# A change to a kernel

A Trainium2 kernel in raw Bass. Each change is traced through the code before it is run; then its result is given, and at the end why.

## The inputs

From the reference program:

~~~python
D_MODEL = 1024
BATCH = 1
SEQ = 256
DEPTH = 1
GRID_W = 64
D_MIX = D_MODEL
D_CONV = D_MIX // 2
D_ATTN = D_MIX - D_CONV
HEAD_DIM = 64
N_HEADS = D_ATTN // HEAD_DIM
CONV_WIDTH = 31
NA_ROWS = 8
NA_COLS = 16
D_FF = -(-8 * D_MODEL // (3 * 256)) * 256
D_IN = 2 * D_CONV + 3 * D_ATTN
EPS = 1e-6
DEPTH_2 = 2
CHUNK = 64
ATTN_WIDTH = D_MODEL // 2
ATTN_HEADS = ATTN_WIDTH // HEAD_DIM
ROPE_DIM = HEAD_DIM // 4
ROPE_THETA = 500000.0
IDX_HEADS = 4
IDX_DIM = 64
IDX_SCALE = (IDX_DIM ** -0.5) * (IDX_HEADS ** -0.5)
TOPK_MAX = 256
QBLOCK = 64
CONV_WIDTH_2 = D_MODEL // 2
CONV_GROUPS = 8
CONV_K = 3
N_BRANCH = 2
MLP_HIDDEN = 4 * D_MODEL
PROJ_SIZES = (ATTN_WIDTH, ATTN_WIDTH, ATTN_WIDTH, IDX_HEADS * IDX_DIM, IDX_DIM, IDX_HEADS,
              CONV_WIDTH_2, CONV_WIDTH_2, CONV_WIDTH_2, N_BRANCH * D_MODEL)
IN_COLS = sum(PROJ_SIZES)
_drawn_inputs = setup_inputs
def setup_inputs(seed=0):
    out = dict(first_inputs(seed))
    for name, value in second_inputs(seed + 1).items():
        if name != "x":
            out[name + "_2"] = value
    return out
def setup_inputs(seed=0):
    import zlib
    import numpy as np
    out = dict(_drawn_inputs(seed))
    spreads = {}
    factors = {'q_norm_g': 5.871,
     'k_norm_g': 7.095,
     'conv_ln_g': 2.86,
     'conv_ln_b': 3.057,
     'norm_final_2': 23.686,
     'rpb': 7.03,
     'norm2_g': 4.217,
     'norm_mix_2': 3.178,
     'norm_mlp_2': 9.408}
    for name, (base, spread) in spreads.items():
        noise = np.random.default_rng([zlib.crc32(name.encode()), seed]).standard_normal(out[name].shape)
        drawn = base * np.exp(spread * noise) if base else spread * noise
        out[name] = __import__('jax').numpy.asarray(drawn.astype(out[name].dtype))
    for name, factor in factors.items():
        out[name] = (out[name] * factor).astype(out[name].dtype)
    return out
~~~

## The kernel

This version passes the check below. Parts that the changes do not touch are left out, as marked.

~~~python
from contextlib import ExitStack, contextmanager
import numpy as np
import concourse.bass as bass
from concourse import mybir
F32 = mybir.dt.float32
F32R = mybir.dt.float32r
ALU = mybir.AluOpType
ACT = mybir.ActivationFunctionType
AX_X = mybir.AxisListType.X
P = 128
D = 1024
T = 256
NT = T // P
KD = D // P
HEADS, DH = 8, 64
DA = HEADS * DH
KA = DA // P
GRID_W, NA_ROWS, NA_COLS = 64, 8, 16
GRID_ROWS = T // GRID_W
TAPS = 31
# ... lines 21 to 38 left out
COLS = 256
UNIT = 2048
# ... lines 41 to 54 left out
G_N1, G_N2, G_DWB, G_LNG, G_LNB, G_QG, G_KG, G_LAYER = 0, 8, 16, 20, 24, 28, 29, 30
LG_MIX, LG_MLP, LG_CONV, LG_N = 0, 8, 16, 28
G_N = G_LAYER + LAYERS * LG_N
# ... lines 58 to 63 left out
SHIFTS = 4
SHIFT_CH = P // SHIFTS
TAP_SETS = (TAPS + SHIFTS - 1) // SHIFTS
SHIFTED = SHIFTS * (TAP_SETS - 1) + T
GROUPS = KA * SHIFTS
HALF_GROUPS = GROUPS // 2
DVE_SETS = 4
# ... lines 71 to 74 left out
class Unit:
# ... lines 76 to 79 left out
    def upto(self, back=0):
        return self.st - back + 1 + RING * self.turns
class Chain:
    def __init__(self, eng, sem):
        self.eng, self.sem, self.n, self.run = eng, sem, 0, 0
# ... lines 85 to 99 left out
def build(nc, d):
# ... lines 101 to 115 left out
    with ExitStack() as ctx:
        def sb(name, shape, dt=F32):
            return ctx.enter_context(nc.sbuf_tensor(name, shape, dt))
        def sem(name):
            return ctx.enter_context(nc.semaphore(name))
# ... lines 121 to 125 left out
        uhl = sb("uhl", [P, KD, 2 * T], F32R)
# ... lines 127 to 131 left out
        vtok = sb("vtok", [P, NT, DA])
        qT = sb("qT", [P, KA, T])
        kT = sb("kT", [P, KA, T])
# ... lines 135 to 139 left out
        ident = sb("ident", [P, P])
        ones = sb("ones", [P, P])
        grow = sb("grow", [P, P])
        krow = sb("krow", [TAP_SETS * GROUPS, P])
        gcol = sb("gcol", [P, G_N])
        kx = sb("kx", [P, TAP_SETS * GROUPS])
# ... lines 146 to 156 left out
        rnb = sb("rnb", [P, T])
# ... lines 158 to 166 left out
        uhi, ulo = uhl[:, :, 0:T], uhl[:, :, T:2 * T]
# ... lines 168 to 184 left out
        crow = qtok[0:DVE_SETS * SHIFTS * KA, 0, 0:P]
        rq = itmp[:, 2, 0:16]
        kcol = itmp[:, 1, 0:DVE_SETS * SHIFTS * KA]
        kst = [v.rearrange("p a b -> p (a b)").rearrange("p (g r m) -> p g r m", g=TAP_SETS, r=2)
# ... lines 189 to 191 left out
        acc = [ctx.enter_context(nc.psum_tensor(f"acc{i}", [P, 512], F32)) for i in range(4)]
        wide = [ctx.enter_context(nc.psum_tensor(f"wide{i}", [P, 2, 512], F32)) for i in range(2)]
        col = [wide[i // 2][:, i % 2, :] for i in range(4)]
        S_BANK, T_BANK, O_BANK = (acc[0], acc[1]), acc[2], acc[3]
        MU, VAR, CONV_BANK = col[1], col[2], (acc[2], acc[3], col[2], col[0])
        landed = [sem(f"landed{i}") for i in range(RING)]
        w_hi = sem("w_hi")
# ... lines 199 to 204 stand in the diff
        par_in = sem("par_in")
        rope_in = sem("rope_in")
        skew_in = sem("skew_in")
        shift_out = sem("shift_out")
        bias_in = sem("bias_in")
        gfin_in = sem("gfin_in")
        out_done = sem("out_done")
# ... lines 212 to 216 left out
        x_new = sem("x_new")
        sq_done = sem("sq_done")
        sd_done = sem("sd_done")
        u_ps = sem("u_ps")
        u_hi = sem("u_hi")
        u_lo = sem("u_lo")
        evac = sem("evac")
        fevac = sem("fevac")
# ... lines 225 to 229 left out
        glu = sem("glu")
# ... lines 231 to 247 left out
        kx_ps = sem("kx_ps")
        kx_sb = sem("kx_sb")
        conv_dve = sem("conv_dve")
        kst_ok = sem("kst_ok")
        sig = sem("sig")
        shift_in = sem("shift_in")
# ... lines 254 to 292 left out
        def whi_v(u, n=COLS):
            return whi[:, u.buf, :].rearrange("p (k n) -> p k n", n=n)
        def wlo_v(u, n=COLS):
            return wlo[:, u.buf, :].rearrange("p (k n) -> p k n", n=n)
# ... lines 297 to 300 left out
        def a_unit(j, turns=0):
            return Unit(j, turns)
        def l_unit(l, j, turns=0):
            return Unit(A_UNITS + j, L_UNITS // RING * l + turns)
        def rotate(eng, link, v, nh, tmp):
            x1, x2 = v[:, :, :, 0:ROPE_HALF], v[:, :, :, ROPE_HALF:2 * ROPE_HALF]
            cos = rope[:, :, 0:ROPE_HALF].unsqueeze(2).broadcast_to([P, NT, nh, ROPE_HALF])
            sin = rope[:, :, ROPE_HALF:2 * ROPE_HALF].unsqueeze(2).broadcast_to([P, NT, nh, ROPE_HALF])
            x1c, x2s, x2c, x1s = (tmp[:, r, 0:NT * nh * ROPE_HALF].rearrange("p (t h r) -> p t h r", t=NT, h=nh)
                                  for r in range(4))
            eng.tensor_tensor(x1c, x1, cos, ALU.mult)
            eng.tensor_tensor(x2s, x2, sin, ALU.mult)
            eng.tensor_tensor(x2c, x2, cos, ALU.mult)
            link(eng.tensor_tensor(x1s, x1, sin, ALU.mult))
            eng.tensor_tensor(x1, x1c, x2s, ALU.subtract)
            return eng.tensor_tensor(x2, x2c, x1s, ALU.add)
        def quarter_count(k, i):
            return 4 * k + i - 3
        def turned(k, i, c):
            return 8 * k + 2 * i + c // 2 + 1
        def quarter_bank(i, c, layer):
# ... lines 322 to 327 stand in the diff
            return chunk_count(k, 1 + 2 * (f // 4), f % 4)
        def bias(t, h):
            first = bias_run[:, h, (GRID_ROWS - 2 - 2 * t) * RPB_COLS:(GRID_ROWS - 2 - 2 * t) * RPB_COLS + 1]
            return bass.AP(tensor=first.tensor, offset=first.offset, ap=[first.ap[0], [RPB_COLS, GRID_ROWS], [1, GRID_W]])
        def mid(buf, s):
            return buf[:, 2 * s:2 * s + 2, :]
        def first_block(a):
            return isinstance(a, int) and a == 0
# ... lines 336 to 338 left out
        def t_bank(a, h):
            return (acc[2], col[3])[h % 2] if first_block(a) else T_BANK
# ... lines 341 to 344 left out
        def _(sp):
            def load(u, src, size=UNIT, free=...):
                free = u if free is ... else free
                if free is not None and not (isinstance(u.turns, int) and u.st < RING):
                    sp.wait_ge(w_lo, free.upto(RING))
                dst = raw[:, u.slot, 0:size].rearrange("p (k n) -> p k n", n=src.shape[-1])
                sp.dma_start(dst, src).then_inc(landed[u.slot], 16)
            for h in range(2):
                cs = slice(h * 512, h * 512 + 512)
                sp.dma_start(x[:, :, cs], d["x"][0].rearrange("(t p) n -> p t n", p=P)[:, :, cs]).then_inc(x_in[h], 16)
            first = w_in[:, :, A_COLS[0]:A_COLS[0] + COLS]
            into = raw[:, 0, :].rearrange("p (k n) -> p k n", n=COLS)
            sp.dma_start(into[:, 0:KD // 2, :], first[:, 0:KD // 2, :]).then_inc(half_in, 16)
            sp.dma_start(into[:, KD // 2:KD, :], first[:, KD // 2:KD, :]).then_inc(landed[0], 16)
            def shift_store(half):
                sp.wait_ge(glu, half + 1)
# ... lines 361 to 363 left out
            def shift(half):
# ... lines 365 to 367 left out
                for s in range(SHIFTS):
                    for c in range(2):
                        src = bass.AP(tensor=d["skew"].tensor, offset=scratch[half].offset + c * half_cu + s,
                                      ap=[[rows_cu, SHIFT_CH], [SHIFT_CH * rows_cu, SHIFTS], [1, SHIFTED]])
                        sp.dma_start(shifted[SHIFT_CH * s:SHIFT_CH * s + SHIFT_CH, SHIFTS * c:SHIFTS * c + SHIFTS, :], src)\
                            .then_inc(shift_in, 16)
# ... lines 374 to 376 left out
            for j in range(1, A_OUT):
# ... lines 378 to 382 left out
                if j == 1:
                    for s in range(SHIFTS):
                        n = (TAPS - s + SHIFTS - 1) // SHIFTS
                        sp.dma_start(krow[0:GROUPS * n, SHIFT_CH * s:SHIFT_CH * s + SHIFT_CH], taps_of(s, n)).then_inc(taps_in, 16)
                    sp.dma_start(crow, d["params"][G_N:G_N + DVE_SETS * SHIFTS * KA, :]).then_inc(taps_in, 16)
# ... lines 388 to 440 left out
            sp.wait_ge(w_lo, A_UNITS + LAYERS * L_UNITS - 2)
            sp.dma_start(gfin, d["norm_final_2"].partition_broadcast(P)).then_inc(gfin_in, 16)
            for t in range(NT):
                for h, ready in ((1, fin), (0, fin_act)):
                    sp.wait_ge(ready, t + 1)
                    cs = slice(h * 512, h * 512 + 512)
                    sp.dma_start(d["out"][0, t * P:(t + 1) * P, cs], xnt[:, t, cs]).then_inc(out_done, 16)
            sp.wait_ge(out_done, 2 * 16 * NT)
        @block.tensor
        def _(pe):
            def mm3(out, l_hi, l_lo, r_hi, r_lo, start, stop):
                pe.matmul(out, l_hi, r_hi, start=start, stop=False)
                pe.matmul(out, l_hi, r_lo, start=False, stop=False)
                return pe.matmul(out, l_lo, r_hi, start=False, stop=stop)
            def token_half(u, h, banks, n=DA, k=None, between=None):
                wh, wl = (w[:, u.buf, 0:KD // 2 * n].rearrange("p (k n) -> p k n", n=n) for w in (whi, wlo))
                pe.wait_ge(w_hi, u.upto())
                for t in range(NT):
                    for f in range(4):
                        tok = slice(t * P, t * P + P)
                        if k is not None:
                            pe.wait_ge(u_lo, chunk_count(k, 2 * h + t, f))
# ... lines 463 to 466 left out
                pe.wait_ge(w_lo, u.upto())
                for t in range(NT):
                    for f in range(4):
                        mm = pe.matmul(banks[t][:, 0:n], uhi[:, 4 * h + f, t * P:t * P + P], wl[:, f, :],
                                       start=False, stop=h == 1 and f == 3)
                mm.then_inc(used, 1)
            def col_features(u, bank, hi_in, lo_in, kc=KD, between=None):
                for c in range(COLS // P):
                    for k in range(kc):
                        cs = slice(c * P, c * P + P)
                        mm = mm3(bank[:, c * T:c * T + T], whi_v(u)[:, k, cs], wlo_v(u)[:, k, cs],
                                 hi_in[:, k, :], lo_in[:, k, :], k == 0, k == kc - 1)
                    if c == 0 and between:
                        between()
                mm.then_inc(used, 1)
            def wide_high(u, n, c, f):
                pe.matmul(col[2 * n + c][:], whi_v(u)[:, f, c * P:c * P + P], uhl[:, f, :], start=f == 0, stop=False)
            def wide_low(u, n):
                pe.wait_ge(w_lo, u.upto())
                for c in range(COLS // P):
                    for f in range(KD):
                        mm = pe.matmul(col[2 * n + c][:, 0:T], wlo_v(u)[:, f, c * P:c * P + P], uhl[:, f, 0:T],
                                       start=False, stop=f == KD - 1)
                mm.then_inc(used, 1)
            def wide_features(u, n, between=None):
                pe.wait_ge(w_hi, u.upto())
                for c in range(COLS // P):
                    for f in range(KD):
                        wide_high(u, n, c, f)
                    if c == 0 and between:
                        between()
                wide_low(u, n)
            def wide_features_after(k, u, n):
                pe.wait_ge(w_hi, u.upto())
                for h in range(2):
                    for c in range(COLS // P):
                        for f in range(4 * h, 4 * h + 4):
                            if c == 0:
                                pe.wait_ge(u_lo, feature_count(k, f))
                            wide_high(u, n, c, f)
# ... lines 507 to 525 stand in the diff
                    if h == 1 and between:
                        between()
                    for c in range(2):
                        tok = slice(t * P, t * P + P)
                        cs = slice(h * 512, h * 512 + 512)
                        mm = mm3(acc[2 * t + h][:], hi_in[:, c, tok], lo_in[:, c, tok],
                                 whi_v(u, D)[:, c, cs], wlo_v(u, D)[:, c, cs], start and c == 0, stop and c == 1)
                return mm
            def rows(u, hi_in, lo_in, start, stop):
                rows_half(u, 0, hi_in, lo_in, start, stop)
# ... lines 536 to 545 stand in the diff
                        pe.wait_ge(u_lo, chunk_count(k, i - 2, 3))
                    tr = pe.transpose(quarter_bank(i, c, layer), x[:, t, f * P:f * P + P], ident[:])
                    if c % 2:
                        tr.then_inc(u_ps, 1)
            def last_rows(parts, k=None, ready=None, layer=False):
                for i, (t, h) in enumerate(QUARTERS):
                    tok, cs = slice(t * P, t * P + P), slice(h * 512, h * 512 + 512)
                    for n, (u, hi_in, lo_in) in enumerate(parts):
                        if i == 0 and ready:
                            ready(n)
                        for c in range(2):
                            mm = mm3(acc[2 * t + h][:], hi_in[:, c, tok], lo_in[:, c, tok],
                                     whi_v(u, D)[:, c, cs], wlo_v(u, D)[:, c, cs], False, n == len(parts) - 1 and c == 1)
                        if i == 3:
                            mm.then_inc(used, 1)
                    if i < 3:
                        mm.then_inc(acc_ok, 1)
                    if k is not None and i in (1, 2):
                        turn_quarter(k, i - 1, layer)
                if k is not None:
                    turn_quarter(k, 2, layer)
            def spread_rn(bank, count):
                pe.wait_ge(diag_ok, count)
                for t in range(NT):
                    mm = pe.matmul(bank[:, t * P:t * P + P], ones[:], diag[:, t, :], start=True, stop=True)
                mm.then_inc(rb_ps, 1)
            def keep_warm(n, bank=col[0]):
                for _ in range(n):
                    pe.matmul(bank[:], zeros[:, 0:P], zeros[:], start=True, stop=True)
            def parameter_transposes():
                pe.wait_ge(par_in, 16)
# ... lines 577 to 585 stand in the diff
                    for c in range(2):
                        for t in range(NT):
                            f = 2 * b + c
                            tr = pe.transpose(bank[:, c * T + t * P:c * T + t * P + P], tok[:, t, f * P:f * P + P], ident[:])
                    tr.then_inc(qk_ps, 1)
            def score_pair(a, p):
                pe.wait_ge(qk_T, 4 * a + 4)
                if p >= 1:
                    pe.wait_ge(s_max, HEADS * a + 2 * p)
                for t in range(NT):
                    n = keys(a, t)
                    for e in range(2):
                        off = DH * e
                        mm = pe.matmul(S_BANK[e][:, t * T:t * T + n], qT[off:off + DH, p, t * P:t * P + P],
                                       kT[off:off + DH, p, 0:n], start=True, stop=not first_block(a))
                        if t == NT - 1 and not first_block(a):
                            mm.then_inc(s_ps, 1)
                    for e in range(2 if first_block(a) else 0):
                        mm = pe.matmul(S_BANK[e][:, t * T:t * T + n], ident16[:], wmask[:].rearrange("p r c -> p (r c)"),
                                       start=False, stop=True)
                        if t == NT - 1:
                            mm.then_inc(s_ps, 1)
            def turn_probs(a, h):
# ... lines 609 to 614 left out
                for kt in range(NT):
                    for t in range(NT):
                        if kt * P >= keys(a, t):
                            continue
                        tr = pe.transpose(t_bank(a, h)[:, kt * T + t * P:kt * T + t * P + P],
                                          expo[h % 4][:, t, kt * P:kt * P + P], ident[:])
                tr.then_inc(p_ps, 1)
            def value_pair(a, p):
# ... lines 623 to 625 left out
                for kt in range(NT):
                    t0 = 0 if kt * P < keys(a, 0) else P
                    for e in range(2):
                        off, h = DH * e, 2 * p + e
                        mm = pe.matmul(O_BANK[off:off + DH, t0:T], vtok[:, kt, h * DH:h * DH + DH],
                                       prob[:, e, kt * T + t0:kt * T + T], start=kt == 0, stop=kt == NT - 1)
                        if kt == NT - 1:
                            mm.then_inc(o_ps, 1)
# ... lines 634 to 646 stand in the diff
            def convolve(c):
                first = DVE_SETS if c < 2 else 0
                for g in range(first, TAP_SETS):
                    for q in range(SHIFTS):
                        mm = pe.matmul(CONV_BANK[c][SHIFT_CH * q:SHIFT_CH * q + SHIFT_CH, 0:T], kst[2 * (c % 2) + q // 2][:, g, q % 2, :],
                                       shifted[:, SHIFTS * (c % 2) + q, SHIFTS * g:SHIFTS * g + T], start=g == first, stop=g == TAP_SETS - 1)
# ... lines 653 to 662 stand in the diff
                    pe.wait_ge(kx_sb, 2)
# ... lines 664 to 690 stand in the diff
            for p in range(HEADS // 2):
                if p + 1 < HEADS // 2:
                    score_pair(0, p + 1)
                pe.wait_ge(evac, A_TOKENS - 1 if p == 0 else A_TOKENS)
                if p == 0:
                    pe.wait_ge(kst_ok, 2)
                    pe.wait_ge(shift_in, 2 * 16 * 2 * SHIFTS)
                else:
                    value_pair(0, p - 1)
                if p < 2:
                    convolve(2 + p)
                    turn_probs(0, 2 * p)
                elif p == 2:
                    pe.wait_ge(conv_sb, KA)
                    for c in range(KA):
                        mm = pe.matmul(MU[:, 0:T], ones[:], y[:, c, :], start=c == 0, stop=c == KA - 1)
                    mm.then_inc(ln_mu, 1)
                    turn_probs(0, 2 * p)
                turn_probs(0, 2 * p + 1)
                if p == 2:
                    pe.wait_ge(w_lo, a_unit(A_OUT).upto())
# ... lines 712 to 715 left out
            for c in range(KA):
                mm = pe.matmul(VAR[:, 0:T], ones[:], lnsq[:, c, :], start=c == 0, stop=c == KA - 1)
            mm.then_inc(ln_var, 1)
            value_pair(0, HEADS // 2 - 1)
            first_rows(1, lambda: pe.wait_ge(o_lo, HEADS // 2)).then_inc(used, 1)
            u, r = a_unit(A_OUT + 1), A_OUT_ROWS[1]
            pe.wait_ge(w_lo, u.upto())
            rows(u, mhi[:, 2 * r:2 * r + 2, :], mlo[:, 2 * r:2 * r + 2, :], False, False)
            def conv_rows(i):
                pe.wait_ge(w_lo, a_unit(A_OUT + 2 + i).upto())
# ... lines 726 to 731 left out
            def ff_block(q, turns, start):
# ... lines 733 to 739 left out
                pe.wait_ge(w_lo, down.upto())
# ... lines 741 to 747 left out
            pe.wait_ge(w_lo, a_unit(A_UNITS - 1).upto())
            pe.wait_ge(ff_lo, FF_BLOCKS)
            last_rows([(a_unit(A_UNITS - 1), mid(mhi, 0), mid(mlo, 0))], 2, layer=True)
            for l in range(LAYERS):
                k = 2 + 2 * l
                for j in range(L_CONV):
# ... lines 754 to 756 left out
                    if j >= 10:
                        pe.wait_ge(fevac, A_FEATURES + L_FEAT * l + j - 9)
# ... lines 759 to 767 left out
                    if j == 3:
# ... lines 769 to 773 left out
                        for t in range(NT):
                            tr = pe.transpose(acc[1][:, t * P:t * P + P], iktok[:, t, :], ident[:])
                        tr.then_inc(idx_ps, 1)
                    if j == 4:
                        pe.wait_ge(idx_T, 2 * l + 2)
                        pe.wait_ge(rb_sb, 3 + l)
                        for h in range(IDX_HEADS):
                            off = 64 * (h % 2)
                            for t in range(NT):
                                mm = pe.matmul(acc[h][:, t * T:t * T + T], iqT[off:off + 64, h // 2, t * P:t * P + P],
# ... lines 784 to 839 left out
                pe.wait_ge(w_lo, l_unit(l, L_UNITS - 1).upto())
# ... lines 841 to 844 left out
        def _(act):
            chain = Chain(act, act_chain)
            def split(u, size=UNIT):
                act.wait_ge(landed[u.slot], u.landed)
                if not (isinstance(u.turns, int) and u.st < SPLIT):
                    act.wait_ge(used, u.upto(SPLIT))
                act.activation(whi[:, u.buf, 0:size], raw[:, u.slot, 0:size], ACT.Copy).then_inc(w_hi, 1)
            def raw_hi(k, gain, at, middle=None, layer=False):
                for i, (t, h) in enumerate(QUARTERS):
                    if i == 2 and middle:
                        middle()
                    for c in range(4):
                        f = 4 * h + c
                        if c % 2 == 0:
                            act.wait_ge(u_ps, turned(k, i, c))
                        act.activation(uhi[:, f, t * P:t * P + P], quarter_bank(i, c, layer), ACT.Copy,
                                       scale=gain[:, at + f:at + f + 1]).then_inc(u_hi, 1)
            def squares(k):
                if isinstance(k, int) and k == 0:
                    for h in range(2):
                        act.wait_ge(x_in[h], 16)
                else:
                    act.wait_ge(x_new, quarter_count(k, 3))
# ... lines 868 to 870 left out
            def deviations(k):
                act.wait_ge(sq_done, NT * k + NT)
                act.activation(sd[:, 0:NT], ss[:, 0:NT], ACT.Sqrt, bias=eps[:, 0:1], scale=1.0 / D).then_inc(sd_done, 1)
            def spread_rn(bank, count):
                act.wait_ge(rb_ps, count)
                act.activation(rnb[:], bank[:, 0:T], ACT.Copy).then_inc(rb_sb, 1)
# ... lines 877 to 881 left out
            def copy_probs(a, h):
# ... lines 883 to 885 left out
                if first_block(a):
                    act.activation(prob[:, h % 2, :], t_bank(a, h)[:], ACT.Copy).then_inc(p_T, 1)
                else:
                    act.activation(prob[:, h % 2, 0:T], T_BANK[:, 0:T], ACT.Copy)
                    act.activation(prob[:, h % 2, T + P:2 * T], T_BANK[:, T + P:2 * T], ACT.Copy).then_inc(p_T, 1)
            def o_split(a, p):
                act.wait_ge(o_ps, HEADS * a + 2 * p + 2)
                act.activation(mhi[:, KA + p, :], O_BANK[:, 0:T], ACT.Copy).then_inc(o_hi, 1)
            def evacuate_tokens(u, n, dst):
                act.wait_ge(used, u.upto())
                for t in range(NT):
                    out = act.activation(dst[:, t, :], col[2 * (n % 2) + t][:], ACT.Copy, scale=rn[:, t:t + 1])
                out.then_inc(evac, 1)
            def copy_turned(a, n, dst, gain=1.0):
                for b in range(2):
                    act.wait_ge(qk_ps, 4 * a + 2 * n + b + 1)
                    act.activation(dst[:, 2 * b:2 * b + 2, :], acc[2 * n + b][:].rearrange("p (c t) -> p c t", c=2),
                                   ACT.Copy, scale=gain).then_inc(qk_T, 1)
            act.dma_start(grow[0:G_N, :], d["params"][0:G_N, :]).then_inc(par_in, 16)
            def parameters():
                act.wait_ge(par_ps, 1)
                act.activation(gcol[:], col[0][:, 0:G_N], ACT.Copy).then_inc(par_sb, 1)
                act.activation(qg[:], col[0][:, G_QG:G_QG + 1], ACT.Copy, scale=SCALE).then_inc(par_sb, 1)
                act.wait_ge(par_sb, 2)
            def split_half(h):
# ... lines 911 to 922 stand in the diff
            for j in range(A_OUT):
                u = a_unit(j)
                n = (j - 6) // 2
                if j == 6 or j == 8:
# ... lines 927 to 948 stand in the diff
                    if j == 5:
                        act.wait_ge(diag_ok, 1)
                    if j == 9:
                        act.wait_ge(glu, 2)
                    evacuate_tokens(u, j // 2, (qtok, ktok, vtok)[j // 2 - 2])
            exps(0, 1)
            split(a_unit(A_OUT + 2))
# ... lines 956 to 978 left out
            for c in range(KA):
                act.wait_ge(ln_y, c + 1)
                act.activation(lne[:, c, :], y[:, c, :], ACT.Sigmoid, bias=gcol[:, G_LNB + c:G_LNB + c + 1],
                               scale=gcol[:, G_LNG + c:G_LNG + c + 1]).then_inc(ln_e, 1)
            split(a_unit(A_OUT + 3))
            for p in range(2):
                act.wait_ge(c_ok, p + 1)
                act.activation(mhi[:, 2 * p:2 * p + 2, :], y[:, 2 * p:2 * p + 2, :], ACT.Copy).then_inc(c_hi, 1)
# ... lines 987 to 993 left out
            def gate_low(q, gate):
                act.wait_ge(used, gate.upto())
                act.activation(ff_e[q].rearrange("p (c t) -> p c t", c=2), wide[0][:, :, T:2 * T], ACT.Copy).then_inc(ff_b, 1)
# ... lines 997 to 999 left out
            def up_low(q, up):
                act.wait_ge(used, up.upto())
                act.activation(ff_e[1 - q].rearrange("p (c t) -> p c t", c=2), wide[1][:, :, T:2 * T], ACT.Copy).then_inc(ff_c, 1)
            def ff_split(h, s, count):
                act.wait_ge(ff_ok, count)
                act.activation(mid(mhi, s), h.rearrange("p (c t) -> p c t", c=2), ACT.Copy).then_inc(ff_hi, 1)
# ... lines 1006 to 1132 left out
        def _(dve):
# ... lines 1134 to 1139 left out
            def residual(k, i, unit, scaled):
# ... lines 1141 to 1146 left out
                if scaled:
                    add = dve.scalar_tensor_tensor(xq, acc[2 * t + h][:], rn[:, t:t + 1], xq, ALU.mult, ALU.add)
                else:
                    add = dve.tensor_tensor(xq, acc[2 * t + h][:], xq, ALU.add)
                add.then_inc(x_new, 1)
            def raw_norm(k, gain, at, unit, scaled, middle=None, layer=False):
                def lo(i):
                    t, h = QUARTERS[i]
                    tok = slice(t * P, t * P + P)
                    for c in range(4):
                        f = 4 * h + c
                        if c % 2 == 0:
                            dve.wait_ge(u_hi, chunk_count(k, i, c + 1))
                        dve.scalar_tensor_tensor(ulo[:, f, tok], quarter_bank(i, c, layer),
                                                 gain[:, at + f:at + f + 1], uhi[:, f, tok].bitcast(F32),
                                                 ALU.mult, ALU.subtract).then_inc(u_lo, 1)
                if unit:
                    residual(k, 0, unit, scaled)
                    residual(k, 1, unit, scaled)
                lo(0)
                if unit:
                    residual(k, 2, unit, scaled)
                lo(1)
                if unit:
                    residual(k, 3, unit, scaled)
                if middle:
                    middle()
                lo(2)
                lo(3)
# ... lines 1176 to 1181 left out
            def softmax_max(a, h):
# ... lines 1183 to 1186 left out
                for t in range(NT):
                    n = keys(a, t)
                    add = bias(t, h) if first_block(a) else wk[:, t, 0:n]
# ... lines 1190 to 1193 left out
                dve.tensor_scalar(nmx[:, h % 4, :], mx[:, h % 4, :], -1.0, None, ALU.mult).then_inc(s_max, 1)
# ... lines 1195 to 1208 left out
            def split_half(h):
                cs = slice(h * UNIT // 2, h * UNIT // 2 + UNIT // 2)
                dve.wait_ge((half_hi, w_hi)[h], 1)
                dve.tensor_tensor(wlo[:, 0, cs], raw[:, 0, cs], whi[:, 0, cs].bitcast(F32), ALU.subtract)\
                    .then_inc((half_lo, w_lo)[h], 1)
            def conv_taps():
                n = 0
                for w in range(DVE_SETS * SHIFTS):
                    for c in range(2):
                        if w:
                            dve.wait_ge(conv_dve, n - 1)
                        tap = kcol[:, w * KA + c:w * KA + c + 1]
                        if w == 0:
                            ins = dve.tensor_scalar(y[:, c, :], cu[:, c, 0:T], tap,
                                                    gcol[:, G_DWB + c:G_DWB + c + 1], ALU.mult, ALU.add)
                        else:
                            ins = dve.scalar_tensor_tensor(y[:, c, :], cu[:, c, w:w + T], tap, y[:, c, :],
                                                           ALU.mult, ALU.add)
                        ins.then_inc(conv_dve, 1)
# ... lines 1228 to 1241 stand in the diff
                dve.wait_ge(glu, i + 1)
            def tap_stationaries(half):
                if half == 0:
                    dve.wait_ge(kx_sb, 1)
                    dve.wait_ge(consts, 4)
                    for s in range(SHIFTS):
                        at = slice(SHIFT_CH * s, SHIFT_CH * s + SHIFT_CH)
                        ins = dve.tensor_copy(mask32[at, :], ident[at, at])
                    link(ins)
                kxv = kx[:].rearrange("p (g r) -> p g r", r=GROUPS)
                for n, out in enumerate(kst):
                    r = HALF_GROUPS * half + 2 * n
                    g = 0 if half else DVE_SETS
                    shape = [P, TAP_SETS - g, 2, SHIFT_CH]
                    ins = dve.tensor_tensor(out[:, g:TAP_SETS, :, :], kxv[:, g:TAP_SETS, r:r + 2].unsqueeze(3).broadcast_to(shape),
                                            mask32.unsqueeze(1).unsqueeze(1).broadcast_to(shape), ALU.mult)
# ... lines 1258 to 1260 left out
                ins.then_inc(kst_ok, 1)
            def conv_evac(c):
                dve.wait_ge(conv_ps, c + 1)
                if c < 2:
                    dve.wait_ge(conv_dve, DVE_TAPS)
                    dve.tensor_tensor(y[:, c, :], CONV_BANK[c][:, 0:T], y[:, c, :], ALU.add).then_inc(conv_sb, 1)
                    return
                dve.tensor_scalar(y[:, c, :], CONV_BANK[c][:, 0:T], gcol[:, G_DWB + c:G_DWB + c + 1], None, ALU.add)\
                    .then_inc(conv_sb, 1)
            def norm_probs(h):
                dve.wait_ge(s_exp, NT * (h + 1))
                link(dve.reciprocal(rden[:, h % 4, :], den[:, h % 4, :]))
                for t in range(NT):
                    ins = dve.tensor_scalar(expo[h % 4][:, t, :], expo[h % 4][:, t, :], rden[:, h % 4, t:t + 1], None, ALU.mult)
                ins.then_inc(p_ok, 1)
            dve.memset(zeros[:], 0.0).then_inc(consts, 1)
            dve.memset(eps[:], EPS).then_inc(consts, 1)
# ... lines 1278 to 1297 stand in the diff
                    dve.wait_ge(qsq, n + 1)
                    dve.tensor_reduce(ss[:], xn[:, 0:2, :].rearrange("p t (h d) -> p (t h) d", d=DH), AX_X, ALU.add)\
                        .then_inc(qss, 1)
                    dve.wait_ge(qsd, n + 1)
                    link(dve.reciprocal(rq, sd[:]))
                    dve.tensor_tensor(tok, tok, rq.unsqueeze(2).broadcast_to([P, NT * HEADS, DH]), ALU.mult)\
                        .then_inc(qk_tok, 1)
                    split(a_unit(j + 2))
                if j == 1:
                    tap_stationaries(0)
                if j == 2:
# ... lines 1309 to 1318 stand in the diff
            softmax_max(0, 1)
            for p in range(HEADS // 2):
                for e in range(2):
                    h = 2 * p + e
                    norm_probs(h)
                    if h + 2 < HEADS:
                        softmax_max(0, h + 2)
# ... lines 1326 to 1331 left out
                for c in range(2 if p == 2 else 0):
                    f = slice(2 * c, 2 * c + 2)
# ... lines 1334 to 1341 left out
            for c in range(KA):
                dve.tensor_tensor(y[:, c, :], y[:, c, :], lnr, ALU.mult).then_inc(ln_y, 1)
# ... lines 1344 to 1348 left out
            for p in range(2):
                f = slice(2 * p, 2 * p + 2)
                dve.wait_ge(ln_e, 2 * p + 2)
                dve.tensor_tensor(y[:, f, :], lnz[:, f, :], lne[:, f, :], ALU.mult).then_inc(c_ok, 1)
            for p in range(2):
                f = slice(2 * p, 2 * p + 2)
                dve.wait_ge(c_hi, p + 1)
                dve.tensor_tensor(mlo[:, f, :], y[:, f, :], mhi[:, f, :].bitcast(F32), ALU.subtract).then_inc(c_lo, 1)
# ... lines 1357 to 1362 left out
            def gate_sum(q, count):
                e = ff_e[q].rearrange("p (c t) -> p c t", c=2)
                dve.wait_ge(ff_b, count)
                dve.tensor_tensor(e, wide[0][:, :, 0:T], e, ALU.add).then_inc(ff_a, 1)
            def gate_scale(q, count):
                e = ff_e[q].rearrange("p (c t) -> p c t", c=2)
                dve.wait_ge(ff_a, count)
                dve.tensor_tensor(e, e, rnb[:].unsqueeze(1).broadcast_to([P, 2, T]), ALU.mult).then_inc(ff_g, 1)
            def up_sum(q, count):
                v = ff_e[1 - q].rearrange("p (c t) -> p c t", c=2)
                dve.wait_ge(ff_c, count)
                dve.tensor_tensor(v, wide[1][:, :, 0:T], v, ALU.add).then_inc(ff_d, 1)
# ... lines 1375 to 1378 left out
            def gated_up(q):
                dve.tensor_tensor(ff_h[q], ff_h[q], ff_e[1 - q], ALU.mult).then_inc(ff_ok, 1)
            def ff_split(h, s, count):
                dve.wait_ge(ff_hi, count)
                dve.tensor_tensor(mid(mlo, s), h.rearrange("p (c t) -> p c t", c=2), mid(mhi, s).bitcast(F32),
                                  ALU.subtract).then_inc(ff_lo, 1)
# ... lines 1385 to 1615 left out
~~~

## The check

Each version is built for the chip and then run in the instruction-level simulator with its race detector on. The run must end, and the outputs must be finite and agree with the reference within bounds. A version can fail by a data race, a semaphore race, a deadlock, NaN or inf, wrong values, a read of memory that it has not written, or a refusal by the build. The simulator fills memory that was never written with NaN and refuses most reads of bytes that still belong to an earlier tile.

## Change 1, to the kernel above

~~~diff
--- before.py
+++ after.py
@@ -199,6 +199,8 @@
         w_lo = sem("w_lo")
         used = sem("used")
         x_in = [sem(f"x_in{h}") for h in range(2)]
+        a_low = sem("a_low")
+        a_sum = sem("a_sum")
         half_in = sem("half_in")
         half_hi = sem("half_hi")
         half_lo = sem("half_lo")
@@ -322,6 +324,8 @@
             pair = ((acc[0], col[2]), (acc[2], col[3]), (acc[1], col[0] if layer else acc[0]),
                     (acc[3], col[1] if layer else acc[2]))[i]
             return pair[c // 2][:, c % 2 * P:c % 2 * P + P]
+        def first_bank(f):
+            return (acc + [col[2], col[3]] + acc)[f][:, 0:T]
         def chunk_count(k, i, c):
             return 16 * k + 4 * i + c + 1
         def feature_count(k, f):
@@ -507,19 +511,19 @@
                         if h == 0 and c == 0:
                             turn_quarter(k, 3)
                 wide_low(u, n)
-            def col_features_after(k, u, bank, ready=None):
+            def first_features(u):
                 for h in range(2):
-                    if ready:
-                        ready(h)
+                    pe.wait_ge((half_hi, w_hi)[h], 1)
                     for c in range(COLS // P):
                         for f in range(4 * h, 4 * h + 4):
                             if c == 0:
-                                pe.wait_ge(u_lo, feature_count(k, f))
-                            cs = slice(c * P, c * P + P)
-                            mm = mm3(bank[:, c * T:c * T + T], whi_v(u)[:, f, cs], wlo_v(u)[:, f, cs],
-                                     uhi[:, f, :], ulo[:, f, :], f == 0 and c == 0, f == KD - 1 and c == 1)
-                        if h == 0 and c == 0 and not ready:
-                            turn_quarter(k, 3)
+                                pe.wait_ge(u_lo, 2 * f + 2)
+                            wide_high(u, 0, c, f)
+                    pe.wait_ge((half_lo, w_lo)[h], 1)
+                    for c in range(COLS // P):
+                        for f in range(4 * h, 4 * h + 4):
+                            mm = pe.matmul(col[c][:, 0:T], wlo_v(u)[:, f, c * P:c * P + P], uhl[:, f, 0:T],
+                                           start=False, stop=f == KD - 1)
                 mm.then_inc(used, 1)
             def rows_half(u, t, hi_in, lo_in, start, stop, between=None):
                 for h in range(2):
@@ -536,10 +540,7 @@
                 rows_half(u, 1, hi_in, lo_in, start, stop).then_inc(used, 1)
             def turn_quarter(k, i, layer=False):
                 t, h = QUARTERS[i]
-                if isinstance(k, int) and k == 0:
-                    pe.wait_ge(x_in[h], 16)
-                else:
-                    pe.wait_ge(x_new, quarter_count(k, i))
+                pe.wait_ge(x_new, quarter_count(k, i))
                 for c in range(4):
                     f = 4 * h + c
                     if i >= 2 and c == 2 and not layer:
@@ -577,9 +578,9 @@
                 pe.transpose(col[0][:, 0:G_N], grow[0:G_N, :], ident[0:G_N, 0:G_N]).then_inc(par_ps, 1)
             def tap_transposes():
                 pe.wait_ge(taps_in, 16 * (SHIFTS + 2))
-                pe.transpose(col[2][:, 0:TAP_SETS * GROUPS], krow[:], ident[:])
+                pe.transpose(acc[2][:, 0:TAP_SETS * GROUPS], krow[:], ident[:])
                 n = DVE_SETS * SHIFTS * KA
-                pe.transpose(col[2][:, P:P + n], crow, ident[0:n, 0:n]).then_inc(kx_ps, 1)
+                pe.transpose(acc[2][:, P:P + n], crow, ident[0:n, 0:n]).then_inc(kx_ps, 1)
             def turn(tok, n):
                 for b in range(2):
                     bank = acc[2 * n + b]
@@ -634,13 +635,14 @@
             pe.wait_ge(consts, 4)
             keep_warm(WARM_START)
             parameter_transposes()
-            for i in range(4):
-                turn_quarter(0, i)
-            def first_half(h):
-                if h:
-                    pe.wait_ge(w_lo, 1)
-                else:
-                    pe.wait_ge(half_lo, 1)
+            for f in range(KD):
+                if f % 4 == 0:
+                    pe.wait_ge(x_in[f // 4], 16)
+                if f >= 6:
+                    pe.wait_ge(u_lo, 2 * (f - 6) + 2)
+                for t in range(NT):
+                    tr = pe.transpose(first_bank(f)[:, t * P:t * P + P], x[:, t, f * P:f * P + P], ident[:])
+                tr.then_inc(u_ps, 1)
             def first_scores():
                 pe.wait_ge(wmask_ok, 5)
                 score_pair(0, 0)
@@ -653,10 +655,10 @@
                 mm.then_inc(conv_ps, 1)
             for j in range(A_OUT):
                 u = a_unit(j)
-                if 0 < j < 4:
-                    pe.wait_ge(w_lo, u.upto())
-                if j in (4, 6):
-                    pe.wait_ge(fevac, j - 2)
+                if 2 <= j <= 4:
+                    pe.wait_ge(a_sum, j - 1)
+                if j == 6:
+                    pe.wait_ge(a_sum, 4)
                 if j == 8:
                     pe.wait_ge(evac, 1)
                 if j == 2:
@@ -664,27 +666,27 @@
                 if j == 3:
                     pe.wait_ge(rb_sb, 1)
                 if j == 0:
-                    col_features_after(0, u, col[0], first_half)
+                    first_features(u)
                 elif j < 4:
-                    col_features(u, col[j % 4], uhi, ulo)
+                    wide_features(u, j % 2)
                 else:
                     n = j // 2 % 2
                     token_half(u, j % 2, col[2 * n:2 * n + 2], between=first_scores if j == A_OUT - 1 else None)
                 if j == 0:
                     tap_transposes()
                 if j == 1:
-                    spread_rn(col[3], 1)
-                if j == 6:
-                    pe.wait_ge(kst_ok, 1)
-                    pe.wait_ge(shift_in, 16 * 2 * SHIFTS)
-                    convolve(0)
-                    convolve(1)
+                    spread_rn(acc[3], 1)
                 if j == 7 or j == 8:
                     n = j - 7
                     pe.wait_ge(qk_tok, n + 1)
                     if n:
                         pe.wait_ge(conv_sb, 2)
                     turn((qtok, ktok)[n], n)
+                if j == 7:
+                    pe.wait_ge(kst_ok, 1)
+                    pe.wait_ge(shift_in, 16 * 2 * SHIFTS)
+                    convolve(0)
+                    convolve(1)
             def first_rows(t, between):
                 r = A_OUT_ROWS[0]
                 return rows_half(a_unit(A_OUT), t, mhi[:, 2 * r:2 * r + 2, :], mlo[:, 2 * r:2 * r + 2, :], True, False, between)
@@ -911,12 +913,22 @@
                 cs = slice(h * UNIT // 2, h * UNIT // 2 + UNIT // 2)
                 act.wait_ge((half_in, landed[0])[h], 16)
                 act.activation(whi[:, 0, cs], raw[:, 0, cs], ACT.Copy).then_inc((half_hi, w_hi)[h], 1)
+            def low_part(j):
+                act.wait_ge(used, a_unit(j).upto())
+                if j >= 2:
+                    act.wait_ge(glu, 1)
+                act.activation(vtok[:, j % 2, :].rearrange("p (c t) -> p c t", c=2), wide[j % 2][:, :, T:2 * T], ACT.Copy)\
+                    .then_inc(a_low, 1)
             act.wait_ge(consts, 4)
             act.activation(sd[:, 2:3], eps[:, 0:1], ACT.Sqrt)
             parameters()
-            raw_hi(0, gcol, G_N1, lambda: split_half(0))
-            split_half(1)
+            for f in range(KD):
+                act.wait_ge(u_ps, f + 1)
+                act.activation(uhi[:, f, :], first_bank(f), ACT.Copy, scale=gcol[:, G_N1 + f:G_N1 + f + 1]).then_inc(u_hi, 2)
+                if f % 4 == 3:
+                    split_half(f // 4)
             split(a_unit(1))
+            low_part(0)
             split(a_unit(2))
             squares(0)
             deviations(0)
@@ -927,22 +939,25 @@
                     act.wait_ge(evac, j // 2 - 2)
                     act.activation(xn[:, 0:2, :], (qtok, ktok)[n][:], ACT.Square).then_inc(qsq, 1)
                 if j:
+                    if j == 9:
+                        copy_turned(0, 1, kT, gcol[:, G_KG:G_KG + 1])
                     split(a_unit(j + 2))
+                if 0 < j < 4:
+                    low_part(j)
                 if j == 6 or j == 8:
                     act.wait_ge(qss, n + 1)
                     act.activation(sd[:], ss[:], ACT.Sqrt, bias=eps[:, 0:1], scale=1.0 / DH).then_inc(qsd, 1)
                 if j == 9:
-                    copy_turned(0, 1, kT, gcol[:, G_KG:G_KG + 1])
                     exps(0, 0)
                 if j == 8:
                     copy_turned(0, 0, qT, qg[:])
                 if j == 0:
                     act.wait_ge(kx_ps, 1)
-                    act.activation(kx[:], col[2][:, 0:TAP_SETS * GROUPS], ACT.Copy).then_inc(kx_sb, 1)
-                    act.activation(kcol, col[2][:, P:P + DVE_SETS * SHIFTS * KA], ACT.Copy).then_inc(kx_sb, 1)
+                    act.activation(kx[:], acc[2][:, 0:TAP_SETS * GROUPS], ACT.Copy).then_inc(kx_sb, 1)
+                    act.activation(kcol, acc[2][:, P:P + DVE_SETS * SHIFTS * KA], ACT.Copy).then_inc(kx_sb, 1)
                 elif j in (1, 3):
                     if j == 1:
-                        spread_rn(col[3], 1)
+                        spread_rn(acc[3], 1)
                     act.wait_ge(fevac, j)
                     act.activation(vtok[:, 0, :], vtok[:, 0, :], ACT.Sigmoid).then_inc(sig, 1)
                 elif j in (5, 7, 9):
@@ -1228,14 +1243,18 @@
                         n += 1
                         yield c
             taps = conv_taps()
+            def halves_sum(j):
+                v = vtok[:, j % 2, :].rearrange("p (c t) -> p c t", c=2)
+                dve.wait_ge(a_low, j + 1)
+                dve.tensor_tensor(v, wide[j % 2][:, :, 0:T], v, ALU.add).then_inc(a_sum, 1)
             def scale_gate_a(i):
-                dve.wait_ge(used, a_unit(2 * i).upto())
-                dve.tensor_tensor(vtok[:, 0, :].rearrange("p (c t) -> p c t", c=2), col[2 * i][:].rearrange("p (c t) -> p c t", c=2),
-                                  rnb[:].unsqueeze(1).broadcast_to([P, 2, T]), ALU.mult).then_inc(fevac, 1)
+                v = vtok[:, 0, :].rearrange("p (c t) -> p c t", c=2)
+                dve.wait_ge(a_sum, 2 * i + 1)
+                dve.tensor_tensor(v, v, rnb[:].unsqueeze(1).broadcast_to([P, 2, T]), ALU.mult).then_inc(fevac, 1)
             def gated(i):
-                dve.wait_ge(used, a_unit(2 * i + 1).upto())
+                dve.wait_ge(a_sum, 2 * i + 2)
                 dve.wait_ge(sig, i + 1)
-                dve.tensor_tensor(vtok[:, 1, :], col[2 * i + 1][:], vtok[:, 0, :], ALU.mult).then_inc(fevac, 1)
+                dve.tensor_tensor(vtok[:, 1, :], vtok[:, 1, :], vtok[:, 0, :], ALU.mult).then_inc(fevac, 1)
                 dve.wait_ge(fevac, 2 * i + 2)
                 dve.tensor_tensor(cu[:, 2 * i:2 * i + 2, PAD:PAD + T], vtok[:, 1, :].rearrange("p (c t) -> p c t", c=2),
                                   rnb[:].unsqueeze(1).broadcast_to([P, 2, T]), ALU.mult).then_inc(glu, 1)
@@ -1278,20 +1297,27 @@
             dve.memset(ones[:], 1.0 / DA).then_inc(consts, 1)
             link(dve.memset(cu[:], 0.0))
             dve.wait_ge(par_sb, 2)
-            raw_norm(0, gcol, G_N1, None, False, lambda: split_half(0))
-            split_half(1)
+            for f in range(KD):
+                dve.wait_ge(u_hi, 2 * f + 2)
+                dve.scalar_tensor_tensor(ulo[:, f, :], first_bank(f), gcol[:, G_N1 + f:G_N1 + f + 1], uhi[:, f, :].bitcast(F32),
+                                         ALU.mult, ALU.subtract).then_inc(u_lo, 2)
+                if f % 4 == 3:
+                    split_half(f // 4)
             split(a_unit(1))
+            halves_sum(0)
             split(a_unit(2))
             inverse(1)
             for j in range(A_OUT):
                 if j and j not in (6, 8):
                     split(a_unit(j + 2))
+                if j in (2, 4):
+                    gated(j // 2 - 1)
+                if 0 < j < 4:
+                    halves_sum(j)
                 if j == 1:
                     dve.wait_ge(rb_sb, 1)
                 if j in (1, 3):
                     scale_gate_a(j // 2)
-                if j in (2, 4):
-                    gated(j // 2 - 1)
                 if j in (6, 8):
                     n = (j - 6) // 2
                     tok = (qtok, ktok)[n][:].rearrange("p t (h d) -> p (t h) d", d=DH)
@@ -1309,10 +1335,9 @@
                     dve.wait_ge(kx_sb, 2)
                 for _ in range(TAPS_AT[j]):
                     next(taps)
-                if j == 7:
+                if j == 8:
                     conv_evac(0)
                     conv_evac(1)
-                if j == 8:
                     tap_stationaries(1)
             dve.wait_ge(bias_in, 16 * 2)
             softmax_max(0, 0)
~~~

### Trace

1. Hunks in order.
 - New semaphores `a_low`, `a_sum`.
 - `first_bank(f)`: acc0-3, col2, col3, acc0, acc1 for f = 0..7.
 - `first_features` replaces `col_features_after`, writing col[0] and col[1].
 - `turn_quarter` loses its k == 0 branch.
 - Tap transposes move from col[2] to acc[2].
 - PE opening transposes go feature by feature.
 - PE unit loop: `a_sum` waits, `wide_features` for j = 1..3, `spread_rn` in acc[3], convolve moved from j = 6 to the end of j = 7.
 - ACT: `low_part`, a per-feature high part, `copy_turned(0, 1, ...)` before `split`, and kx reads from acc[2].
 - DVE: `halves_sum`, scale/gate now on vtok, a per-feature low part, `gated` moved up, `conv_evac` moved from j = 7 to j = 8.

2. Counts of the opening. PE increments `u_ps` once per feature, 8 in all; the old `turned(0, ...)` reached 8*0+2*3+2/2+1 = 8. ACT adds 2 to `u_hi` per feature, 16 in all, and DVE adds 2 to `u_lo`, 16 in all; `chunk_count(0, 3, 3)` is 0+12+3+1 = 16. Later `chunk_count(k, ...)` values with k >= 1 keep their base. DVE's wait `2 * f + 2` matches the u_hi step: 2, 8, 16 for f = 0, 3, 7.

3. Can PE overwrite a bank that ACT or DVE still reads? f = 6 reuses acc0 after `u_lo` >= 2, which is DVE's completion of f = 0, itself after `u_hi` 2 from ACT. f = 7 reuses acc1 after u_lo >= 4. ACT on f+1 and DVE on f stand in different banks. The Trainium skill's PSUM page says that two engines on one bank and quadrant collide even when both read; here, for one feature, they share a bank only in the order ACT, `u_hi`, DVE. No conflict.

4. col[0] holds the transposed parameters, read by ACT in `parameters()`. `first_features` writes col[0] after `u_lo` >= 2, which follows u_hi, which follows ACT's `par_sb` 2. Ordered. Both features of x are covered: `x_in[f // 4]` is awaited at f = 0 and f = 4, and `ident` by `consts` 4.

5. Arithmetic of `first_features`. For c = 0, `wide_high` runs f = 0..3 with start at f = 0 on col[0], then c = 1 on col[1]; the stationary is whi, the moving operand 512 columns of [uhi | ulo], exactly one bank. The low matmuls add wlo*uhi into 0:T with start=False, where bits are set. The second half repeats for f = 4..7, stop at 7. The waits for the weights are `half_hi`/`w_hi` 1 and `half_lo`/`w_lo` 1, all on split_half. `low_part` copies columns T:2T (whi*ulo) and `halves_sum` adds columns 0:T. The total is the same three products as `mm3`. The view `(c t)` matches the old 512-column feature layout.

6. wide bank reuse. Unit 0 uses wide[0], 1 uses wide[1], 2 wide[0], 3 wide[1], 4 and 5 wide[0], 6 and 7 wide[1]. PE waits `a_sum` 1, 2, 3 at j = 2, 3, 4 and 4 at j = 6, each being the DVE sum of the last user, after ACT's `a_low`. j = 1 overwrites features 4 and 5 in col2/col3, whose DVE reads are covered by the u_lo waits up to 16 in unit 0. At j = 8 `evac` 1 remains.

7. Is vtok safe under its new load? low_part(0) writes row 0, low_part(1) row 1. `scale_gate_a(0)` waits a_sum 1, writes row 0, `fevac` 1; ACT sigmoid, `sig` 1. `gated(0)` waits a_sum 2 and sig 1, writes row 1 in place, waits `fevac` 2, reads row 1 into cu, glu 1. low_part(2) and low_part(3) wait `glu` 1, after both rows' last read. scale_gate_a(1) waits a_sum 3, gated(1) a_sum 4 and sig 2. evacuate into vtok at j = 9 waits glu 2. The RAW pairs on DVE all go through semaphores.

8. Does `glu` make a cycle? ACT j = 2: split(4), then low_part(2) waiting glu 1. DVE j = 2: split(4), which needs ACT's split(4), then gated(0), then halves_sum(2). gated precedes halves_sum, and sig 1 came at ACT j = 1. Had the old order stayed, halves_sum(2) would wait a_low 3 before glu 1; the moved `gated` breaks that. At j = 4 gated(1) waits sig 2, given by ACT j = 3 after fevac 3, from scale_gate_a(1) at DVE j = 3. Even if split(4) needs `used` 3, PE unit 2 needs only a_sum 1 and kx_sb 2. It closes.

9. acc[2] and acc[3] early use. Tap transposes follow unit 0, so feature 2's reads are past; ACT reads them after `kx_ps`, and PE waits `kx_sb` 2 at j = 2. spread_rn in acc[3] follows feature 3's reads; `rb_sb` 1 is awaited at j = 3. convolve(0)/(1) at j = 7 write both banks later, then `turn(ktok, 1)` at j = 8 waits `conv_sb` 2.

10. Moved convolve. PE j = 7: token half, qk_tok 1, turn(qtok) in acc0/acc1, kst_ok 1, shift_in, convolve. DVE j = 8: qk_tok 2, split(10), conv_evac waits conv_ps, then tap_stationaries(1). PE j = 8 increments `used` 9 before waiting qk_tok 2 and conv_sb 2, so ACT's split(10) can proceed. conv_evac(1) precedes tap_stationaries(1), so kst is overwritten after its reads. ACT j = 9 now copies kT before split(11), which only needs DVE j = 8; PE's `first_scores` then finds qk_T 4.

11. One place stays open: convolve now needs unit 8 split through qsd 1 (ACT's split(8) precedes its `qss` wait). If SP's second `shift` waits on the convolution before issuing that load, the queue would block. The deciding SP lines are left out. Likewise, `squares(0)`'s output buffer is left out; low_part(0) fills vtok row 0 before it on ACT.

12. Legality: DVE takes one PSUM input in each new instruction, fp32 reads; ACT reads PSUM to SBUF; the DMA path is untouched. The riskiest new access is low_part(2) overwriting vtok row 0; `act.wait_ge(glu, 1)` closes it. No printed line yields a fault; the forecast is a pass, with residual risk at the unseen shift placement.

Verdict before the run: it passes the check (chance of passing: 80 in 100).

### Result

The version passed the check. It also gave the right result on a Trainium2 chip.

## Why change 1 passed

A near version failed with a data race:

~~~text
PsumBankConflict: PSUM bank conflict (core 0): Activation READ(acc0) and the earlier PE WRITE(acc0) both use PSUM bank 0, partitions 0-31, and nothing orders them: the earlier instruction is PE instruction #11 and engine Activation is only synchronized with PE instructions through #9.
Prior Instruction I-558 :  PE Matmult out=[dt.float32@acc0_set+384:[[512, 128], [1, 128]]] in=[dt.float32@ident_set:[[128, 128], [1, 128]], dt.float32@x_set+1152:[[2048, 128], [1, 128]]] start_tensor_calc=True stop_tensor_calc=True is_transpose=True tile_size=(128, 128) tile_position=(0, 0)  update:S[u_ps]++1
[cut]
~~~

From that version to this one:

~~~diff
--- before.py
+++ after.py
@@ -326,5 +326,5 @@
             return pair[c // 2][:, c % 2 * P:c % 2 * P + P]
         def first_bank(f):
-            return acc[f // 2][:, f % 2 * T:f % 2 * T + T]
+            return (acc + [col[2], col[3]] + acc)[f][:, 0:T]
         def chunk_count(k, i, c):
             return 16 * k + 4 * i + c + 1
@@ -639,4 +639,6 @@
                 if f % 4 == 0:
                     pe.wait_ge(x_in[f // 4], 16)
+                if f >= 6:
+                    pe.wait_ge(u_lo, 2 * (f - 6) + 2)
                 for t in range(NT):
                     tr = pe.transpose(first_bank(f)[:, t * P:t * P + P], x[:, t, f * P:f * P + P], ident[:])
@@ -1309,4 +1311,6 @@
                 if j and j not in (6, 8):
                     split(a_unit(j + 2))
+                if j in (2, 4):
+                    gated(j // 2 - 1)
                 if 0 < j < 4:
                     halves_sum(j)
@@ -1315,6 +1319,4 @@
                 if j in (1, 3):
                     scale_gate_a(j // 2)
-                if j in (2, 4):
-                    gated(j // 2 - 1)
                 if j in (6, 8):
                     n = (j - 6) // 2
~~~

The change runs the opening as a pipeline: PE transposes feature after feature while ACT and DVE read earlier ones. The easiest break is PE sharing a PSUM bank with them. `return (acc + [col[2], col[3]] + acc)[f][:, 0:T]` gives features 0 to 5 six different banks. Features 6 and 7 return to acc0 and acc1 behind `pe.wait_ge(u_lo, 2 * (f - 6) + 2)`, values 2 and 4, which follow DVE's, and so ACT's, reads of features 0 and 1.

The near version used `acc[f // 2][:, f % 2 * T:f % 2 * T + T]`, so features 0 and 1 shared acc0. The message's PE write is feature 1, t = 1: output column 256 + 128 = 384, input offset 1024 + 128 = 1152. The ACT read of acc0 is feature 0's copy, which waits only for `u_ps` 1, set by #9, two transposes before #11; feature 1's copy would wait for #11 itself. Its columns are disjoint from the write's; the bank is what counts. That is the message's rule and also the PSUM skill page's: a TensorE write and a ScalarE read in one bank and quadrant collide even at different columns.

That version's later instruction order was not run, because this conflict came first. The passing version ran right on the chip too; no chip run of the near one is shown.

The trace in hindsight. The forecast was right. Step 3 decided it: six distinct banks, then acc0 and acc1 again after `u_lo` 2 and 4.

Step 8 is false in "needs only a_sum 1 and kx_sb 2": unit 2 also waits for `w_hi` and `w_lo` at `u.upto()`, which is 3. Step 10 is false in "which only needs DVE j = 8": `copy_turned` waits for PE's `qk_ps` 3 and 4. Two smaller slips: step 4's "Both features of x" should be both halves, of four features each, and step 12's "one PSUM input in each new instruction" should be at most one, since the rewritten `scale_gate_a` and `gated` read no PSUM.

Step 8's `used` 3 was a supposition, SPLIT being left out. Step 11 rested on left-out lines: where the second `shift` stands on SP, and what `squares(0)` writes. The pass shows that neither broke this run.

To carry over. When a change lets PE fill PSUM for one feature while other engines read an earlier one, check that the features in flight lie in different banks, not merely different columns, and that each reused bank waits for its last reader.
